# A change to a kernel

A Trainium2 kernel in raw Bass. Each change is traced through the code before it is run; then its result is given, and at the end why.

## The inputs

From the reference program:

~~~python
D_MODEL = 1024
BATCH = 1
SEQ = 512
DEPTH = 2
GRID_W = 64
CTX_LEN = 256
N_EVEN = (DEPTH + 1) // 2
N_ODD = DEPTH // 2
EPS = 1e-6
ML_HEADS = 4
ML_DK = 64
ML_DV = 128
ML_CHUNK = 64
SC_WIDTH = D_MODEL // 2
CONV_K = 3
HYB_SIZES = (ML_HEADS * ML_DK, ML_HEADS * ML_DK, ML_HEADS * ML_DV, ML_HEADS * ML_DV, 4 * ML_HEADS, SC_WIDTH, SC_WIDTH, SC_WIDTH)
HYB_IN = sum(HYB_SIZES)
HYB_OUT = ML_HEADS * ML_DV + SC_WIDTH
ATT_HEADS = 16
KV_HEADS = 4
HEAD_DIM = 64
ATT_IN = (ATT_HEADS + 2 * KV_HEADS) * HEAD_DIM
Q_BLOCK = 128
ROPE_THETA = 10000.0
MLP_HIDDEN = 4 * D_MODEL
MEM_LEN = 256
ROPE_THETA_2 = 500000.0
MLA_HEADS = 8
MLA_NOPE = 64
MLA_ROPE = 32
MLA_V = 64
MLA_Q_LORA = 384
MLA_KV_LORA = 256
DIFF_HEADS = 8
DIFF_D = 64
DIFF_ROT = DIFF_D // 4
MEM_HEADS = 4
MEM_HD = 128
N_BRANCH = 3
D_FF = 4 * D_MODEL
DEEPNORM_ALPHA = (2 * DEPTH) ** 0.25
DEEPNORM_BETA = (8 * DEPTH) ** -0.25
LN_EPS = 1e-5
MLA_OUT = MLA_HEADS * MLA_V
DIFF_QK = DIFF_HEADS * 2 * DIFF_D
def setup_inputs(seed=0):
    out = dict(first_inputs(seed))
    for name, value in second_inputs(seed + 1).items():
        if name != "x":
            out[name + "_2"] = value
    return out
def setup_inputs(seed=0):
    import zlib
    import numpy as np
    out = dict(_drawn_inputs(seed))
    spreads = {}
    factors = {'mlstm_norm_g': 5.931,
     'q_norm_g': 8.0,
     'k_norm_g': 8.0,
     'b_gate_2': 8.0,
     'mla_q_norm_2': 8.0,
     'mla_kv_norm_2': 8.0,
     'mla_w_uq_2': 3.527,
     'diff_lambda_2': 5.394,
     'diff_subln_2': 8.0}
    for name, (base, spread) in spreads.items():
        noise = np.random.default_rng([zlib.crc32(name.encode()), seed]).standard_normal(out[name].shape)
        drawn = base * np.exp(spread * noise) if base else spread * noise
        out[name] = __import__('jax').numpy.asarray(drawn.astype(out[name].dtype))
    for name, factor in factors.items():
        out[name] = (out[name] * factor).astype(out[name].dtype)
    return out
~~~

## The kernel

This version passes the check below. Parts that the changes do not touch are left out, as marked.

~~~python
from contextlib import ExitStack, contextmanager
# ... lines 2 to 8 stand in the diff
TOK = CTX + SEQ
HALF = TOK // 2
X0 = CTX
EPS, LN_EPS = 1e-6, 1e-5
# ... lines 13 to 17 left out
ADA_SLOTS = 3
WORDS = 1024
ALL_SEGS = ((0, HALF), (HALF, HALF))
X_SEGS = ((X0, SEQ),)
PARTS = ((0, CTX, 1), (X0, SEQ, 0))
class Count:
    def __init__(self, credit=0):
        self.base, self.k = credit, 0
    def next(self, n=1):
        self.k += n
        return self.base + self.k
# ... lines 29 to 33 left out
        self.scored, self.exps_done, self.maxima_ready, self.combined = Count(), Count(), Count(), Count()
        self.high_done, self.low_ready, self.raw_done, self.turned_ready = Count(), Count(), Count(), Count()
        self.operands_ready, self.values_ready = Count(), Count()
        self.output_done, self.roots_done, self.diag_ready, self.scaled = Count(), Count(), Count(), Count()
# ... lines 38 to 46 left out
    def __init__(self, done, entered, free=None):
        self.done, self.entered, self.free = done, entered, free
        self.at, self.count, self.uses = 0, Count(), [Count() for _ in range(4)]
    def take(self, pe):
        b = self.at % 4
        self.at += 1
        pe.wait_ge(self.free[b], self.uses[b].next())
        return b
    def look(self, eng):
        b = self.at % 4
        self.at += 1
        eng.wait_ge(self.done, self.count.next())
        return b
    def skip(self, n=1):
        self.at += n
        self.count.next(n)
@contextmanager
def repeat(eng, trips, tiles, n_tiles, counts=(), chain=None):
# ... lines 65 to 73 left out
    tiles.at = 0
# ... lines 75 to 86 left out
    tiles.at = 0
    for (c, s), (b, k) in zip(pairs, starts):
        c.base, c.k = b, k + trips * s
def build(nc, a, out, n_blocks, extra):
    with ExitStack() as ctx:
        def sb(name, shape, dt=F32):
            return ctx.enter_context(nc.sbuf_tensor(name, shape, dt))
        def sem(name):
            return ctx.enter_context(nc.semaphore(name))
        psum = ctx.enter_context(nc.psum_tensor("psum", [P, 8, 512], F32))
        X = sb("X", [P, KT, TOK])
        Hh, Hl = sb("Hh", [P, KT, TOK], F32R), sb("Hl", [P, KT, TOK], F32R)
        Gh, Gl = sb("Gh", [P, KT, TOK], F32R), sb("Gl", [P, KT, TOK], F32R)
        raw = sb("raw", [P, 2, WORDS])
        Wh, Wl = sb("Wh", [P, 2, WORDS], F32R), sb("Wl", [P, 2, WORDS], F32R)
        M = sb("M", [P, 4096])
        hand = sb("hand", [P, 2, 512])
        Ph, Pl = sb("Ph", [P, 2, 512], F32R), sb("Pl", [P, 2, 512], F32R)
        Qh, Ql = sb("Qh", [P, 512], F32R), sb("Ql", [P, 512], F32R)
        Kh, Kl = sb("Kh", [P, TOK], F32R), sb("Kl", [P, TOK], F32R)
        Vh, Vl = sb("Vh", [P, 6, P], F32R), sb("Vl", [P, 6, P], F32R)
        diag = sb("diag", [P, 4, P], F32R)
        S0, S1 = sb("S0", [P, 512]), sb("S1", [P, 512])
        tab = sb("tab", [P, 4 * SEQ])
        const = sb("const", [P, CONST_COLS])
        ident, ones, bones, rot0, rot1, rot2 = (const[:, i * P:(i + 1) * P] for i in range(6))
        groups_to_rows = const[:, 6 * P:6 * P + 2]
        onesr = sb("onesr", [P, P], F32R)
        vec = sb("vec", [P, NVEC])
        lvec = sb("lvec", [P, NLVEC])
        mod = sb("mod", [P, 12, KT, 2])
        sc = sb("sc", [P, 64])
        acol = sb("acol", [P, 2, 6, 4])
        silu = sb("silu", [P, KT, 32])
        ada_sum = sb("ada_sum", [P, 2, 2 * P])
        stage = sb("stage", [P, ADA_SLOTS, WORDS])
        soft = sb("soft", [P, 12])
# ... lines 124 to 129 left out
        tile_done = sem("tile_done")
        bank_free = [sem(f"bank_free{b}") for b in range(4)]
        acc_done, acc_free = sem("acc_done"), sem("acc_free")
        handed, hand_free = sem("handed"), sem("hand_free")
        v_chain, a_chain = sem("v_chain"), sem("a_chain")
        for_pe, for_act = sem("for_pe"), sem("for_act")
        loaded, layer_loaded, stored = sem("loaded"), sem("layer_loaded"), sem("stored")
        masks_loaded = sem("masks_loaded")
        ada_landed = [sem(f"ada_landed{s}") for s in range(4)]
        stage_landed = [sem(f"stage_landed{s}") for s in range(ADA_SLOTS)]
        ada_used, ada_summed = sem("ada_used"), sem("ada_summed")
        x_final, loops_entered = sem("x_final"), sem("loops_entered")
        layer_used, rows_done, sines = sem("layer_used"), sem("rows_done"), sem("sines")
        scored, exps_done, maxima_ready, combined = sem("scored"), sem("exps_done"), sem("maxima_ready"), sem("combined")
        high_done, low_ready, raw_done, turned_ready = sem("high_done"), sem("low_ready"), sem("raw_done"), sem("turned_ready")
        operands_ready, values_ready = sem("operands_ready"), sem("values_ready")
        output_done, roots_done, diag_ready, scaled = sem("output_done"), sem("roots_done"), sem("diag_ready"), sem("scaled")
        block = ctx.enter_context(nc.Block())
        ada_read = []
        names = dict(locals())
        pe_program(nc, block, names, n_blocks)
        @block.sync
        def _(sp):
            sp.dma_start(const[:], a["const"]).then_inc(loaded, 16)
            sp.dma_start(vec[:], a["vec"]).then_inc(loaded, 16)
            for dst, src in ((X[:, :, 0:CTX], a["ctxT"].rearrange("(k p) t -> p k t", p=P)),
                             (X[:, :, X0:TOK], a["xT"].rearrange("(k p) t -> p k t", p=P))):
                sp.dma_start(dst, src).then_inc(loaded, 16)
            for n in range(ADA_FIRST):
# ... lines 159 to 161 left out
                sp.dma_start(M[:, s * WORDS:(s + 1) * WORDS], a["ada"][n, :, :]).then_inc(ada_landed[s], 16)
# ... lines 163 to 186 left out
        def _(pool):
            pool.sem_inc(w_low, 2)
            with pool.Fori(0, n_blocks // 2) as i:
                for s in range(2):
                    pool.wait_ge(w_high, 2 * i + s + 1)
                    for q in range(4):
                        c = slice(q * WORDS // 4, (q + 1) * WORDS // 4)
                        last = pool.tensor_tensor(Wl[:, s, c], raw[:, s, c], Wh[:, s, c].bitcast(F32), ALU.subtract)
# ... lines 195 to 197 left out
VEC, LVEC = {}, {}
# ... lines 199 to 202 left out
    at = 0
# ... lines 204 to 207 left out
NVEC, NLVEC = VEC[None], LVEC[None]
# ... lines 209 to 228 left out
def act_program(nc, block, v, n_blocks, extra):
    X, M, hand, raw, Wh, psum, vec, lvec, sc, tab = (v[n] for n in ("X", "M", "hand", "raw", "Wh", "psum", "vec", "lvec", "sc", "tab"))
    S0, S1, D32 = v["S0"], v["S1"], v["D32"]
    handed, hand_free, a_chain, for_act = v["handed"], v["hand_free"], v["a_chain"], v["for_act"]
    @block.scalar
    def _(act):
        tiles = Tiles(v["tile_done"], v["loops_entered"])
# ... lines 236 to 238 left out
        def next_weights():
            s = blocks[0] % 2
            blocks[0] += 1
            act.wait_ge(v["w_landed"][s], landed[s].next(16))
            act.activation(Wh[:, s], raw[:, s], ACT.Copy).then_inc(v["w_high"], 1)
# ... lines 244 to 252 left out
        def from_bank(b, n, func, p=slice(0, P), **kw):
            give(psum[p, b, 0:n], func, n, p, **kw)
        def loop(trips, n_tiles, n_blocks, n_hand, n_wants, n_pv=0, more=()):
            assert n_blocks % 2 == 0 and n_hand % 2 == 0
            counts = [(landed[0], 8 * n_blocks), (landed[1], 8 * n_blocks), (given, n_hand), (wants, n_wants), (pv, n_pv)]
            return repeat(act, trips, tiles, n_tiles, counts + list(more))
        def used(n=1):
            for _ in range(n):
                b = tiles.look(act)
            next_weights()
            return b
# ... lines 264 to 307 left out
        def attend(nk, keys_per, scale, ahead=None):
# ... lines 309 to 318 left out
        def sums(*copies):
            act.wait_ge(v["acc_done"], pv.base + (pv.k + 2))
            for dst, src in copies:
                last = act.activation(S0[dst, :], src, ACT.Copy)
            last.then_inc(handed, 1)
# ... lines 324 to 334 left out
        norm(ALL_SEGS, squared=True)
# ... lines 336 to 383 left out
        norm(ALL_SEGS)
        shifted_rms(ALL_SEGS, 0, 1)
        mlp(ALL_SEGS)
        norm(ALL_SEGS)
# ... lines 388 to 407 stand in the diff
        shifted_rms(X_SEGS, 1, 1)
        mlp(X_SEGS)
        act.wait_ge(for_act, wants.next())
        act.dma_start(M[:, 0:512].bitcast(I32), v["a"]["pos"]).then_inc(v["layer_loaded"], 16)
        for j in range(2):
            for t in (2 * j + 1, 2 * j):
                act.wait_ge(for_act, wants.next())
                act.activation(tab[:, t * 512:(t + 1) * 512], S0[:], ACT.Sin).then_inc(v["sines"], 1)
        act.wait_ge(for_act, wants.next())
        act.dma_start(M[:, 0:2048].rearrange("p (k t) -> p k t", t=CTX),
# ... lines 418 to 424 stand in the diff
            act.wait_ge(v["layer_loaded"], 64 + 16 * l)
            second_act(act, v, tiles, used, give, from_bank, loop, norm, mlp, attend, sums, shifted_layer_norm, wants,
                       next_weights, diff_counts)
        last_weights()
def second_act(act, v, tiles, used, give, from_bank, loop, norm, mlp, attend, sums, shifted_layer_norm, wants,
               next_weights, diff_counts):
    lvec, sc, psum = v["lvec"], v["sc"], v["psum"]
# ... lines 432 to 441 left out
    for _ in range(6):
# ... lines 443 to 445 left out
        from_bank(tiles.look(act), SEQ, ACT.Sqrt, scale=1.0 / n, bias=sc[:, 60:61])
    with loop(4, 24, 2, 0, 0, 8):
        for _ in range(2):
# ... lines 449 to 456 left out
        for _ in range(2):
# ... lines 458 to 462 left out
    for m in range(KT):
        used()
    norm(X_SEGS, mean=True)
    shifted_layer_norm(LVEC["ln1_b"], True)
# ... lines 467 to 472 stand in the diff
    def halves(x):
        return x.rearrange("p (a t) -> p a t", t=CTX)
    def exps(n):
        s, j = n % 3, n % 2
        act.wait_ge(v["maxima_ready"], counts.maxima_ready.next())
        for c in range(2):
            last = act.activation(stage[:, s, c * SEQ:(c + 1) * SEQ], psum[:, 4 + 2 * j + c, :], ACT.Exp,
                                  bias=soft[:, 4 * j + c:4 * j + c + 1], accum_out=soft[:, 4 * j + 2 + c:4 * j + 3 + c])
        last.then_inc(v["exps_done"], 1)
    def take_raw(c, scale=1.0):
        b = tiles.look(act)
        act.activation(X[:, 2 * c:2 * c + 2, 0:CTX], halves(psum[:, b, :]), ACT.Copy, scale=scale).then_inc(v["raw_done"], 1)
        next_weights()
    def high_weights(qt):
        b = tiles.look(act)
        act.activation(Hh[:, qt // 2:KT:2, qt % 2 * P:(qt % 2 + 1) * P], psum[:, b, :].rearrange("p (a q) -> p a q", q=P),
                       ACT.Copy).then_inc(v["high_done"], 1)
# ... lines 490 to 492 left out
    def high_values(b):
        act.activation(Vh[:, 0:4, :], psum[:, b, :].rearrange("p (a d) -> p a d", d=P), ACT.Copy).then_inc(v["high_done"], 1)
    def output():
        b = tiles.look(act)
        act.activation(S0[:], psum[:, b, :], ACT.Copy)
        act.activation(S1[:], psum[:, b, :], ACT.Square).then_inc(v["output_done"], 1)
# ... lines 499 to 501 left out
    def high_output(head):
        act.wait_ge(v["scaled"], counts.scaled.next())
        act.activation(Gh[:, head, X0:TOK], S0[:], ACT.Copy).then_inc(v["high_done"], 1)
# ... lines 505 to 512 left out
        more, before = h < 7, h > 0
# ... lines 514 to 545 left out
def pe_program(nc, block, v, n_blocks):
    Hh, Hl, Gh, Gl, Wh, Wl = (v[n] for n in ("Hh", "Hl", "Gh", "Gl", "Wh", "Wl"))
    Ph, Pl, Qh, Ql, Kh, Kl, Vh, Vl = (v[n] for n in ("Ph", "Pl", "Qh", "Ql", "Kh", "Kl", "Vh", "Vl"))
    psum, S0, S1, M, tab, diag, onesr = (v[n] for n in ("psum", "S0", "S1", "M", "tab", "diag", "onesr"))
    ones, bones, ident, rot0, rot1, rot2 = (v[n] for n in ("ones", "bones", "ident", "rot0", "rot1", "rot2"))
    @block.tensor
    def _(pe):
        tiles = Tiles(v["tile_done"], v["loops_entered"], v["bank_free"])
        n_block, low, ready, acc = [0], Count(2), Count(), Count()
        p_slot = [0]
        def weights(width=P):
            s = n_block[0] % 2
            n_block[0] += 1
            pe.wait_ge(v["w_low"], low.next())
            return tuple(w[:, s].rearrange("p (k m) -> p k m", m=width) for w in (Wh, Wl))
        def loop(trips, n_tiles, n_blocks, n_ready, n_acc=0, more=()):
            return repeat(pe, trips, tiles, n_tiles, [(low, n_blocks), (ready, n_ready), (acc, n_acc)] + list(more))
        def wait_ready(n=1):
            pe.wait_ge(v["for_pe"], ready.next(n))
        def mm3(dst, a, b, first, last):
            pe.matmul(dst, a[0], b[0], start=first, stop=False)
            pe.matmul(dst, a[0], b[1], start=False, stop=False)
            return pe.matmul(dst, a[1], b[0], start=False, stop=last)
        def project(w, cols, act, t0, n, per_k=None, ks=range(KT), m=P):
# ... lines 570 to 575 left out
            mm.then_inc(v["tile_done"], 1)
        def project_tokens(w, cols, act_tile, token_tiles, ks=range(KT)):
# ... lines 578 to 583 left out
            mm.then_inc(v["tile_done"], 1)
        def exact(dst_rows, n, lhsT, rhs):
            b = tiles.take(pe)
            pe.matmul(psum[0:dst_rows, b, 0:n], lhsT, rhs, start=True, stop=True).then_inc(v["tile_done"], 1)
        H, G = (Hh, Hl), (Gh, Gl)
# ... lines 589 to 606 left out
        def attend(rows, nk, keys_per, accs, wait_acc=True, ahead=None):
# ... lines 608 to 612 left out
                              start=True, stop=True).then_inc(v["tile_done"], 1)
# ... lines 614 to 621 left out
                          stop=True).then_inc(v["tile_done"], 1)
# ... lines 623 to 643 left out
        silu, ada_sum = v["silu"], v["ada_sum"]
# ... lines 645 to 666 left out
                    mm.then_inc(v["tile_done"], 1)
# ... lines 668 to 674 left out
            mm.then_inc(v["tile_done"], 1)
# ... lines 676 to 687 left out
        for t0, n in ALL_SEGS:
# ... lines 689 to 694 left out
            mm.then_inc(v["tile_done"], 1)
        pe.wait_ge(v["rows_done"], 2)
        point = 0
        for h in range(ML_HEADS):
# ... lines 699 to 710 left out
            for group, g0, n in ((0, 0, CTX), (1, X0, SEQ)):
# ... lines 712 to 730 left out
                for kt, dirs in steps + ((None, ""),):
                    if kt is not None:
                        b = tiles.take(pe)
                        keys = slice(kt * P, (kt + 1) * P)
                        mm3(psum[:, b, 0:n], (Kh[0:64, keys], Kl[0:64, keys]), (q7[0][:, g0:g0 + n], q7[1][:, g0:g0 + n]),
                            True, True).then_inc(v["tile_done"], 1)
# ... lines 737 to 752 left out
        for m in range(KT):
            w = weights()
            for t0, n in ALL_SEGS:
                project(w, slice(0, P), G, t0, n)
        stats(ALL_SEGS)
        wait_ready(2 * KT)
# ... lines 759 to 787 stand in the diff
            project(w, slice(0, P), G, X0, SEQ)
        stats(X_SEGS)
# ... lines 790 to 796 stand in the diff
            wait_ready(KT)
            for m in range(6):
                w = weights()
                project(w, slice(0, P), H, X0, SEQ)
# ... lines 801 to 808 left out
            with loop(4, 24, 2, 2 * 7, 1):
                for e in range(2):
# ... lines 811 to 815 left out
                    for k in range(3):
                        mm = mm3(psum[0:96, b, :], (uq[0][:, k], uq[1][:, k]), cq[k], k == 0, k == 2)
                    mm.then_inc(v["tile_done"], 1)
# ... lines 819 to 822 left out
                    mm.then_inc(v["tile_done"], 1)
# ... lines 824 to 843 left out
            branch(2, (weights, project, wait_ready), H, G, True)
            for m in range(KT):
                w = weights()
                project(w, slice(0, P), G, X0, SEQ, per_k=1 if m == 0 else 0)
            stats(X_SEGS, mean=True)
# ... lines 849 to 854 stand in the diff
    ones, ident, rot2 = v["ones"], v["ident"], v["rot2"]
    def scores(n):
        j, q = n % 2, slice(n % 4 * P, (n % 4 + 1) * P)
        pe.wait_ge(v["exps_done"], counts.exps_done.next())
        for i, (x, y) in enumerate(((Qh, Kh), (Qh, Kl), (Ql, Kh))):
            for c in range(2):
                rows = slice(64 * c, 64 * c + 64)
                mm = pe.matmul(psum[:, 4 + 2 * j + c, :], x[rows, q], y[rows, 0:SEQ], start=i == 0, stop=i == 2)
                if i == 2:
                    mm.then_inc(v["scored"], 1)
    def turned_weights(n):
        b = tiles.take(pe)
        pe.wait_ge(v["combined"], counts.combined.next())
        for kt in range(4):
            mm = pe.transpose(psum[:, b, kt * P:(kt + 1) * P], stage[:, n % 3, kt * P:(kt + 1) * P], ident)
        mm.then_inc(v["tile_done"], 1)
# ... lines 871 to 873 left out
    def turned_values():
        b = tiles.take(pe)
        pe.wait_ge(v["raw_done"], counts.raw_done.next())
        for tt in range(4):
            mm = pe.transpose(psum[:, b, tt * P:(tt + 1) * P], X[:, 6 + tt // 2, tt % 2 * P:(tt % 2 + 1) * P], ident)
        mm.then_inc(v["tile_done"], 1)
# ... lines 880 to 883 left out
        dst = psum[:, b, :].rearrange("p (a t) -> p a t", a=2)
        for kt in range(4):
            mm = mm3(dst, (Vh[:, kt, :], Vl[:, kt, :]), tuple(x[:, 2 * kt:2 * kt + 2, 0:CTX] for x in (Hh, Hl)), kt == 0, kt == 3)
        mm.then_inc(v["tile_done"], 1)
    def square_sums():
        b = tiles.take(pe)
        pe.wait_ge(v["output_done"], counts.output_done.next())
        for qt in range(4):
            mm = pe.matmul(psum[:, b, qt:qt + 1], S1[:, qt * P:(qt + 1) * P], ones[:, 0:1], start=True, stop=True)
        mm.then_inc(v["tile_done"], 1)
    def spread_roots():
        pe.wait_ge(v["diag_ready"], counts.diag_ready.next())
        exact(P, SEQ, ones, hand[:, 0, :])
# ... lines 897 to 905 left out
        more, before = h < 7, h > 0
# ... lines 907 to 934 left out
    weights, project, wait_ready = tools
    for m in range(0, KT, 2 if paired else 1):
        for _ in range(2 if paired else 1):
# ... lines 938 to 946 left out
def dve_program(nc, block, v, a, out):
    X, M, tab, hand, psum, S0, S1 = (v[n] for n in ("X", "M", "tab", "hand", "psum", "S0", "S1"))
    Hh, Hl, Gh, Gl, Kh, Kl, Qh, Ql, Vh, Vl, Ph, Pl = (v[n] for n in ("Hh", "Hl", "Gh", "Gl", "Kh", "Kl", "Qh", "Ql", "Vh", "Vl", "Ph", "Pl"))
    vec, lvec, mod, sc, ident, ones, diag, acol = (v[n] for n in ("vec", "lvec", "mod", "sc", "ident", "ones", "diag", "acol"))
    D32, selh, masks, arow = v["D32"], v["selh"], v["masks"], v["arow"]
    chain_sem = v["v_chain"]
    @block.vector
    def _(dve):
        tiles = Tiles(v["tile_done"], v["loops_entered"])
# ... lines 956 to 958 left out
        def do(ins):
            ins.then_inc(chain_sem, 1)
            dve.wait_ge(chain_sem, chain.next())
        def tt(dst, x, y, op):
            do(dve.tensor_tensor(dst, x, y, op))
        def ts(dst, x, s0, op0, s1=None, op1=None):
            do(dve.tensor_scalar(dst, x, s0, s1, op0, op1) if op1 else dve.tensor_scalar(dst, x, s0, None, op0))
        def stt(dst, x, s, y, op0, op1):
            do(dve.scalar_tensor_tensor(out=dst, in0=x, scalar=s, in1=y, op0=op0, op1=op1))
        def cp(dst, x):
            do(dve.tensor_copy(dst, x))
        def split(hi, lo, x):
            cp(hi, x)
            tt(lo, x, hi.bitcast(F32), ALU.subtract)
# ... lines 973 to 975 left out
        def take(n, p=slice(0, P)):
            dve.wait_ge(v["handed"], took.next())
            s = slot[0] % 2
            slot[0] += 1
            return hand[p, s, 0:n]
        def give_back():
            dve.sem_inc(v["hand_free"], 1)
        def look():
            b = tiles.look(dve)
            return b
        def free(b):
            dve.sem_inc(v["bank_free"][b], 1)
        def for_pe():
            dve.sem_inc(v["for_pe"], 1)
        def for_act():
            dve.sem_inc(v["for_act"], 1)
        def loop(trips, n_tiles, n_hand, n_pv=0, links=512, more=()):
            return repeat(dve, trips, tiles, n_tiles, [(took, n_hand), (pv, n_pv)] + list(more), (chain_sem, chain, links))
        def rstd_of(dst, n, p=slice(0, P)):
            do(dve.reciprocal(dst, take(n, p)))
            give_back()
        def bank_rstd(dst, n):
            b = look()
            rstd_of(dst, n)
            free(b)
# ... lines 1001 to 1011 left out
        def rms(segs, layer, which, summed=False):
            shift, scale = (0, 1) if which == 0 else (3, 4)
            T = (tab[:, 0:SEQ], tab[:, SEQ:2 * SEQ])
# ... lines 1015 to 1035 left out
        def layer_norm(gcol, bcol, to_h):
# ... lines 1037 to 1057 left out
            T = lambda k: M[:, k * SEQ:(k + 1) * SEQ]
# ... lines 1059 to 1103 left out
        def attend(nk, keys_per, ahead=None):
# ... lines 1105 to 1139 left out
        def heads_of_64(tile):
            reciprocal_sums()
            tt(S1[0:64, :], psum[0:64, 4, :], S0[0:64, :], ALU.mult)
            tt(S1[64:128, :], psum[0:64, 5, :], S0[64:128, :], ALU.mult)
            dve.sem_inc(v["acc_free"], 1)
            split_to(Gh[:, tile, X0:TOK], Gl[:, tile, X0:TOK], S1[:])
        def ones_in_v():
            do(dve.memset(Vh[:, :, 64:128].bitcast(F32), 1.0))
            do(dve.memset(Vl[:, :, 64:128].bitcast(F32), 0.0))
        def values(b, dst, n_tiles, width):
            split(Vh[:, dst:dst + n_tiles, 0:width], Vl[:, dst:dst + n_tiles, 0:width],
                  psum[:, b, 0:n_tiles * width].rearrange("p (a d) -> p a d", d=width))
            free(b)
# ... lines 1153 to 1191 left out
        rms(ALL_SEGS, 0, 0, summed=True)
        t0, f = tab[0:4, 0:TOK], tab[0:4, TOK:2 * TOK]
# ... lines 1194 to 1230 left out
        for h in range(ML_HEADS):
# ... lines 1232 to 1248 left out
            for group, g0, n in ((0, 0, CTX), (1, X0, SEQ)):
# ... lines 1250 to 1268 left out
                T = tab[:, 0:n]
# ... lines 1270 to 1330 left out
        add_gated(ALL_SEGS, 2)
        rms(ALL_SEGS, 0, 1)
        mlp(ALL_SEGS, 5)
# ... lines 1334 to 1386 stand in the diff
        mlp(X_SEGS, 6 + 5)
        for_act()
        dve.wait_ge(v["layer_loaded"], 32)
# ... lines 1390 to 1407 left out
        dve.wait_ge(v["layer_loaded"], 48)
        for k in range(KT):
            half = M[:, k * CTX:(k + 1) * CTX]
# ... lines 1411 to 1418 stand in the diff
            for j in range(2):
                tt(sc[0:64, 16 + j:17 + j], lvec[0:64, lam + 2 * j:lam + 2 * j + 1], lvec[0:64, lam + 2 * j + 1:lam + 2 * j + 2], ALU.mult)
            for_pe()
# ... lines 1422 to 1452 left out
            T, R = M[:, 5 * SEQ:6 * SEQ], (M[:, 6 * SEQ:7 * SEQ], M[:, 7 * SEQ:8 * SEQ])
# ... lines 1454 to 1504 left out
            with loop(2, 18, 4, 4) as i:
                for e in range(2):
# ... lines 1507 to 1518 left out
                    dve.sem_inc(v["acc_free"], 1)
# ... lines 1520 to 1528 left out
            layer_norm(LVEC["ln1_g"], LVEC["ln1_b"], True)
            ts(X[:, :, X0:TOK], X[:, :, X0:TOK], ALPHA, ALU.mult)
            mlp(X_SEGS, None)
# ... lines 1532 to 1537 stand in the diff
    def halves(x):
        return x.rearrange("p (a t) -> p a t", t=CTX)
    sinD, cosD = (halves(x) for x in tables)
    turned = X[:, 4:6, 0:CTX]
    diag = v["hand"][:, 0, :].rearrange("p (b q) -> p b q", q=P)
    def maxima(n):
        j = n % 2
        dve.wait_ge(v["scored"], counts.scored.next(2))
        dve.tensor_reduce(soft[:, 4 * j:4 * j + 2], psum[:, 4 + 2 * j:6 + 2 * j, :], AXX, ALU.max,
                          negate=True).then_inc(v["maxima_ready"], 1)
    def combine(n):
# ... lines 1549 to 1557 left out
    def high():
        dve.wait_ge(v["high_done"], counts.high_done.next())
    def low_weights(qt, b):
        high()
        at = (slice(None), slice(qt // 2, KT, 2), slice(qt % 2 * P, (qt % 2 + 1) * P))
        tt(Hl[at], psum[:, b, :].rearrange("p (a q) -> p a q", q=P), Hh[at].bitcast(F32), ALU.subtract)
        free(b)
        if qt == 3:
            dve.sem_inc(v["low_ready"], 1)
    def raw_taken(b):
        dve.wait_ge(v["raw_done"], counts.raw_done.next())
        free(b)
# ... lines 1570 to 1580 left out
    def low_values(b):
        high()
        tt(Vl[:, 0:4, :], psum[:, b, :].rearrange("p (a d) -> p a d", d=P), Vh[:, 0:4, :].bitcast(F32), ALU.subtract)
        free(b)
        dve.sem_inc(v["values_ready"], 1)
# ... lines 1586 to 1596 left out
    def low_output(head):
        high()
        tt(Gl[:, head, X0:TOK], S0[:], Gh[:, head, X0:TOK].bitcast(F32), ALU.subtract)
# ... lines 1600 to 1657 left out
def weight_blocks(w):
    import numpy as np
    def block(m, cols, rows=slice(None), width=P):
        part = m[rows, cols:cols + width]
        return part.reshape(-1, P, width).transpose(1, 0, 2).reshape(P, -1)
    def joined(*cols):
        return block(np.concatenate(cols, axis=1), 0)
# ... lines 1665 to 1684 left out
    for m in range(KT):
        yield block(w["hyb_w_out"][0], m * P)
    yield from mlp(w["mlp_w1"][0], w["mlp_w2"][0])
# ... lines 1688 to 1698 stand in the diff
    for l in range(2):
        w_in, wb = w["w_in_2"][l], w["w_branch_2"][l]
        for t in range(5):
# ... lines 1702 to 1806 left out
~~~

## The check

Each version is built for the chip and then run in the instruction-level simulator with its race detector on. The run must end, and the outputs must be finite and agree with the reference within bounds. A version can fail by a data race, a semaphore race, a deadlock, NaN or inf, wrong values, a read of memory that it has not written, or a refusal by the build. The simulator fills memory that was never written with NaN and refuses most reads of bytes that still belong to an earlier tile.

## Change 1, to the kernel above

~~~diff
--- before.py
+++ after.py
@@ -2,7 +2,7 @@
 import concourse.bass as bass
 from concourse import mybir
 F32, F32R, I32 = mybir.dt.float32, mybir.dt.float32r, mybir.dt.int32
-ACT, ALU, AXX = mybir.ActivationFunctionType, mybir.AluOpType, mybir.AxisListType.X
+ACT, ALU, AXX, AXXY = mybir.ActivationFunctionType, mybir.AluOpType, mybir.AxisListType.X, mybir.AxisListType.XY
 P = 128
 D, KT = 1024, 8
 CTX, SEQ = 256, 512
@@ -388,20 +388,8 @@
         shifted_rms(ALL_SEGS, 1, 0)
         act.wait_ge(for_act, wants.next())
         act.dma_start(M[:, 0:1024], v["a"]["axial"]).then_inc(v["layer_loaded"], 16)
-        with loop(4, 68, 4, 4, 0, 24):
-            used(2)
-            used()
-            used()
-            for _ in range(2):
-                from_bank(tiles.look(act), HALF, ACT.Sqrt, scale=1.0 / 64, bias=sc[:, 60:61])
-            for _ in range(2):
-                from_bank(tiles.look(act), SEQ, ACT.Sqrt, scale=1.0 / 64, bias=sc[:, 60:61])
-            used()
-            tiles.skip(3)
-            for qt in range(2):
-                for _ in range(2):
-                    attend(6, 2, 64 ** -0.5)
-                sums((slice(0, 64), psum[64:128, 4, :]), (slice(64, 128), psum[64:128, 5, :]))
+        diff_counts = DiffCounts()
+        attention_act(act, v, tiles, next_weights, diff_counts)
         for m in range(KT):
             used()
         norm(X_SEGS)
@@ -418,7 +406,6 @@
                       v["a"]["memT"].rearrange("(k p) t -> p k t", p=P)).then_inc(v["layer_loaded"], 16)
         act.wait_ge(v["layer_loaded"], 48)
         act.sem_inc(v["exps_done"], 2)
-        diff_counts = DiffCounts()
         with loop(2, SECOND_TILES, 162, 192 - 104 - 8, 2 + 2 * KT, 40, diff_counts.per_layer("act")) as l:
             act.wait_ge(v["layer_used"], 1 + l)
             act.dma_start(lvec[:], v["a"]["lvec"][l, :, :]).then_inc(v["layer_loaded"], 16)
@@ -467,6 +454,120 @@
     mlp(X_SEGS)
     norm(X_SEGS, mean=True)
     shifted_layer_norm(LVEC["ln2_b"], False)
+def attention_views(v):
+    flat = v["stage"].rearrange("p s c -> p (s c)")
+    exps = [flat[:, 1536 * s:1536 * (s + 1)] for s in range(2)]
+    k32, k2 = v["tab"][:, 0:TOK], v["tab"][:, TOK:2 * TOK]
+    M = v["M"]
+    q_raw, q_sq = ([M[:, (t + j) * SEQ:(t + j + 1) * SEQ] for j in range(2)] for t in (2, 4))
+    v_raw = M[:, 6 * SEQ:6 * SEQ + TOK]
+    soft = v["ada_sum"][:, 0, :]
+    root_q = [[soft[:, 20 + 16 * p + 8 * t:28 + 16 * p + 8 * t] for t in range(2)] for p in range(2)]
+    return exps, k32, k2, q_raw, q_sq, v_raw, soft[:, 12:14], soft[:, 14:16], soft[:, 16:18], soft[:, 52:66], root_q
+def key_rows(wide, narrow, i, qt):
+    q = slice(qt % 2 * P, (qt % 2 + 1) * P)
+    return wide[:, 4 * i:4 * i + 4, q] if i < 2 else narrow[:].rearrange("p k (a q) -> p (k a) q", a=2)[:, :, q]
+def attention_act(act, v, tiles, next_weights, counts):
+    psum, vec = v["psum"], v["vec"]
+    Gh, Ph, Kh, Qh, Vh = (v[n] for n in ("Gh", "Ph", "Kh", "Qh", "Vh"))
+    exp, k32, k2, q_raw, q_sq, v_raw, neg, bias, total, roots, root_q = attention_views(v)
+    def exps(g, u):
+        act.wait_ge(v["maxima_ready"], counts.maxima_ready.next())
+        t, qt = u // 4, u % 4
+        for a in range(2):
+            e = exp[u % 2][:, TOK * a:TOK * (a + 1)].rearrange("p (c k) -> p c k", c=2)
+            act.activation(e, psum[:, 4 + 2 * a:6 + 2 * a, 0:HALF], ACT.Exp, scale=root_q[g % 2][t][:, 2 * qt + a:2 * qt + a + 1],
+                           bias=bias[:, a:a + 1], accum_out=total[:, a:a + 1]).then_inc(v["exps_done"], 1)
+    def high_weights(u):
+        for i in range(3):
+            b = tiles.look(act)
+            act.activation(key_rows(Gh, Ph, i, u % 4), psum[:, b, :].rearrange("p (k q) -> p k q", q=P),
+                           ACT.Copy).then_inc(v["high_done"], 1)
+    def high_output(g, t, half):
+        b = tiles.look(act)
+        mine, q = slice(64 * (g % 2), 64 * (g % 2) + 64), slice(X0 + 256 * half, X0 + 256 * half + 256)
+        for a in range(2):
+            act.activation(Gh[64 * a:64 * a + 64, 2 * g + t, q], psum[mine, b, 256 * a:256 * a + 256],
+                           ACT.Copy).then_inc(v["high_done"], 1)
+    def keys():
+        for j in range(2):
+            b = tiles.look(act)
+            c = slice(j * HALF, (j + 1) * HALF)
+            act.activation(k32[:, c], psum[:, b, 0:HALF], ACT.Copy)
+            act.activation(k2[:, c], psum[:, b, 0:HALF], ACT.Square).then_inc(v["raw_done"], 1)
+        next_weights()
+    def queries(t):
+        b = tiles.look(act)
+        act.activation(q_raw[t], psum[:, b, :], ACT.Copy, scale=vec[:, VEC["qg"]:VEC["qg"] + 1])
+        act.activation(q_sq[t], psum[:, b, :], ACT.Square).then_inc(v["raw_done"], 1)
+        next_weights()
+    def values():
+        for j in range(2):
+            b = tiles.look(act)
+            act.activation(v_raw[:, j * HALF:(j + 1) * HALF], psum[:, b, 0:HALF], ACT.Copy).then_inc(v["raw_done"], 1)
+        next_weights()
+    def root(n):
+        b = tiles.look(act)
+        act.activation(roots[:, 0:n], psum[:, b, 0:n], ACT.Sqrt, scale=1.0 / 64, bias=v["sc"][:, 60:61]).then_inc(v["roots_done"], 1)
+    def high_keys():
+        act.activation(Kh[:], k32, ACT.Copy).then_inc(v["high_done"], 1)
+    def high_queries(t):
+        act.activation(Qh[:], q_raw[t], ACT.Copy).then_inc(v["high_done"], 1)
+    def high_values():
+        for c, n in ((0, 4), (4, 2)):
+            b = tiles.look(act)
+            act.activation(Vh[:, c:c + n, :], psum[:, b, 0:n * P].rearrange("p (k d) -> p k d", d=P), ACT.Copy).then_inc(v["high_done"], 1)
+    keys()
+    queries(0)
+    root(14)
+    tiles.skip(2)
+    queries(1)
+    values()
+    tiles.skip(2)
+    root(8)
+    act.wait_ge(v["turned_ready"], counts.turned_ready.next())
+    high_keys()
+    high_queries(0)
+    high_values()
+    for g in range(4):
+        more = g < 3
+        for u in range(8):
+            exps(g, u)
+            if u == 3:
+                high_queries(1)
+            if u == 7 and more:
+                high_keys()
+                high_queries(0)
+            if u % 2:
+                if u > 1:
+                    high_output(g, (u - 3) // 4, (u - 3) // 2 % 2)
+                elif g > 0:
+                    high_output(g - 1, 1, 1)
+            if g or u:
+                high_weights(u - 1)
+            if u == 0:
+                tiles.skip(1)
+                if more:
+                    keys()
+            if u == 1 and g == 2:
+                high_values()
+            if more:
+                if u == 2:
+                    queries(0)
+                if u == 3:
+                    root(14)
+                if u == 4:
+                    tiles.skip(2)
+                    queries(1)
+                if u == 5:
+                    tiles.skip(1)
+                if u == 6:
+                    tiles.skip(1)
+                    root(8)
+                    if g == 1:
+                        values()
+    high_weights(7)
+    high_output(3, 1, 1)
 def diff_act(act, v, tiles, next_weights, counts):
     psum, X, stage, soft, S0, S1 = (v[n] for n in ("psum", "X", "stage", "soft", "S0", "S1"))
     Hh, Gh, Kh, Qh, Vh = (v[n] for n in ("Hh", "Gh", "Kh", "Qh", "Vh"))
@@ -759,29 +860,8 @@
         mlp(ALL_SEGS)
         stats(ALL_SEGS)
         wait_ready(2 * KT)
-        q_raw, q_sq = ([M[:, (t + j) * SEQ:(t + j + 1) * SEQ] for j in range(2)] for t in (2, 4))
-        with loop(4, 68, 4, 36, 2):
-            w = weights()
-            for t0, n in ALL_SEGS:
-                project(w, slice(0, P), H, t0, n)
-            for _ in range(2):
-                w = weights()
-                project(w, slice(0, P), H, X0, SEQ)
-            wait_ready()
-            for j in range(2):
-                exact(P, HALF, bones, tab[:, TOK + j * HALF:TOK + (j + 1) * HALF])
-            for sq in q_sq:
-                wait_ready()
-                exact(P, SEQ, bones, sq)
-            w = weights()
-            project_tokens(w, slice(0, 64), h_tokens, range(6))
-            for x in (tab[:, X0:TOK], *q_raw):
-                wait_ready()
-                exact(P, SEQ, rot0, x)
-            for qt in range(2):
-                wait_ready()
-                for a in range(2):
-                    attend(slice(64 * a, 64 * a + 64), 6, 2, (4 + a,), a == 0)
+        diff_counts = DiffCounts()
+        attention_pe(pe, v, tiles, weights, project, mm3, exact, diff_counts)
         wait_ready()
         for m in range(KT):
             w = weights()
@@ -790,7 +870,6 @@
         wait_ready(KT)
         mlp(X_SEGS)
         wait_ready()
-        diff_counts = DiffCounts()
         with loop(2, SECOND_TILES, 162, SECOND_READY, 4 + 4, diff_counts.per_layer("pe")):
             wait_ready()
             exact(P, 2, ones[0:64, :], v["sc"][0:64, 16:18])
@@ -849,6 +928,126 @@
             wait_ready(KT)
             mlp(X_SEGS)
             stats(X_SEGS, mean=True)
+def attention_pe(pe, v, tiles, weights, project, mm3, exact, counts):
+    psum, hand, ident, ones, bones, rot0 = (v[n] for n in ("psum", "hand", "ident", "ones", "bones", "rot0"))
+    H, G, Ph, Pl = (v["Hh"], v["Hl"]), (v["Gh"], v["Gl"]), v["Ph"], v["Pl"]
+    Qh, Ql, Kh, Kl, Vh, Vl = (v[n] for n in ("Qh", "Ql", "Kh", "Kl", "Vh", "Vl"))
+    exp, k32, k2, q_raw, q_sq, v_raw = attention_views(v)[:6]
+    def scores(g, u):
+        q = slice(u % 4 * P, (u % 4 + 1) * P)
+        if g or u:
+            pe.wait_ge(v["exps_done"], counts.exps_done.next(2))
+        if u % 4 == 0:
+            pe.wait_ge(v["operands_ready"], counts.operands_ready.next())
+        for c in range(2):
+            k = slice(c * HALF, (c + 1) * HALF)
+            for i, (x, y) in enumerate(((Qh, Kh), (Qh, Kl), (Ql, Kh))):
+                for a in range(2):
+                    rows = slice(64 * a, 64 * a + 64)
+                    mm = pe.matmul(psum[:, 4 + 2 * a + c, 0:HALF], x[rows, q], y[rows, k], start=i == 0, stop=i == 2)
+                    if i == 2:
+                        mm.then_inc(v["scored"], 1)
+    def turned_weights(u):
+        for i in range(3):
+            b = tiles.take(pe)
+            if i == 0:
+                pe.wait_ge(v["combined"], counts.combined.next(2))
+            for k in range(2):
+                for a in range(2):
+                    at = TOK * a + (2 * i + k) * P
+                    mm = pe.transpose(psum[:, b, (2 * k + a) * P:(2 * k + a + 1) * P], exp[u % 2][:, at:at + P], ident)
+            mm.then_inc(v["tile_done"], 1)
+    def output(first_of_values):
+        b = tiles.take(pe)
+        pe.wait_ge(v["low_ready"], counts.low_ready.next(2))
+        if first_of_values:
+            pe.wait_ge(v["values_ready"], counts.values_ready.next())
+        dst = psum[:, b, :].rearrange("p (a q) -> p a q", a=2)
+        for kt in range(6):
+            w = [g[:, 2 * kt:2 * kt + 2, 0:CTX] if kt < 4 else p[:, kt - 4, :].rearrange("p (a q) -> p a q", a=2)
+                 for g, p in zip(G, (Ph, Pl))]
+            mm = mm3(dst, (Vh[:, kt, :], Vl[:, kt, :]), w, kt == 0, kt == 5)
+        mm.then_inc(v["tile_done"], 1)
+    def keys():
+        w = weights()
+        for t0, n in ALL_SEGS:
+            project(w, slice(0, P), H, t0, n)
+    def queries():
+        project(weights(), slice(0, P), H, X0, SEQ)
+    def square_sums(t):
+        b = tiles.take(pe)
+        pe.wait_ge(v["raw_done"], counts.raw_done.next(3 if t == 0 else 1))
+        at = 0
+        if t == 0:
+            for tt in range(6):
+                pe.matmul(psum[:, b, at:at + 1], k2[:, tt * P:(tt + 1) * P], bones[:, 0:1], start=True, stop=True)
+                at += 1
+        for qt in range(4):
+            mm = pe.matmul(psum[:, b, at:at + 2], q_sq[t][:, qt * P:(qt + 1) * P], bones[:, 0:P:64], start=True, stop=True)
+            at += 2
+        mm.then_inc(v["tile_done"], 1)
+    def spread_roots():
+        pe.wait_ge(v["diag_ready"], counts.diag_ready.next())
+        flat = hand[:].rearrange("p s c -> p (s c)")
+        for j in range(2):
+            exact(P, HALF, ones, flat[:, j * HALF:(j + 1) * HALF])
+    def rotated_keys():
+        pe.wait_ge(v["scaled"], counts.scaled.next())
+        exact(P, SEQ, rot0, k32[:, X0:TOK])
+    def rotated_queries(t):
+        exact(P, SEQ, rot0, q_raw[t])
+    def turned_values():
+        pe.wait_ge(v["raw_done"], counts.raw_done.next(2))
+        for c, n in ((0, 4), (4, 2)):
+            b = tiles.take(pe)
+            for i in range(n):
+                mm = pe.transpose(psum[:, b, i * P:(i + 1) * P], v_raw[:, (c + i) * P:(c + i + 1) * P], ident)
+            mm.then_inc(v["tile_done"], 1)
+    keys()
+    queries()
+    square_sums(0)
+    spread_roots()
+    queries()
+    keys()
+    rotated_keys()
+    rotated_queries(0)
+    square_sums(1)
+    turned_values()
+    for g in range(4):
+        more = g < 3
+        for u in range(8):
+            scores(g, u)
+            if u % 2:
+                if u > 1:
+                    output(u == 3 and g % 2 == 0)
+                elif g > 0:
+                    output(False)
+            if g or u:
+                turned_weights(u - 1)
+            if u == 0:
+                rotated_queries(1)
+                if more:
+                    keys()
+            if u == 1 and g == 2:
+                turned_values()
+            if more:
+                if u == 2:
+                    queries()
+                if u == 3:
+                    square_sums(0)
+                if u == 4:
+                    spread_roots()
+                    queries()
+                if u == 5:
+                    rotated_keys()
+                if u == 6:
+                    rotated_queries(0)
+                    square_sums(1)
+                    if g == 1:
+                        keys()
+    counts.exps_done.next(2)
+    turned_weights(7)
+    output(False)
 def diff_pe(pe, v, tiles, weights, project, mm3, exact, counts):
     psum, X, stage, S1, hand = (v[n] for n in ("psum", "X", "stage", "S1", "hand"))
     Hh, Hl, Qh, Ql, Kh, Kl, Vh, Vl = (v[n] for n in ("Hh", "Hl", "Qh", "Ql", "Kh", "Kl", "Vh", "Vl"))
@@ -1334,53 +1533,8 @@
         rms(ALL_SEGS, 1, 0)
         for_act()
         dve.wait_ge(v["layer_loaded"], 16)
-        cosA, sinA = M[:, 0:SEQ], M[:, SEQ:2 * SEQ]
-        q_raw, q_sq = ([M[:, (t + j) * SEQ:(t + j + 1) * SEQ] for j in range(2)] for t in (2, 4))
-        ones_in_v()
-        with loop(4, 68, 30, 24, links=544) as g:
-            k32, k2 = tab[:, 0:TOK], tab[:, TOK:2 * TOK]
-            for t0_, n in ALL_SEGS:
-                b = look()
-                cp(k32[:, t0_:t0_ + n], psum[:, b, 0:n])
-                free(b)
-            tt(k2, k32, k32, ALU.mult)
-            for_pe()
-            for x, sq in zip(q_raw, q_sq):
-                b = look()
-                cp(x, psum[:, b, :])
-                free(b)
-                tt(sq, x, x, ALU.mult)
-                for_pe()
-            for j in range(2):
-                bank_rstd((S0, S1)[j][:, 0:HALF], HALF)
-            for j, (t0_, n) in enumerate(ALL_SEGS):
-                kk = k32[:, t0_:t0_ + n]
-                stt(kk, kk, vec[:, VEC["kg"]:VEC["kg"] + 1], (S0, S1)[j][:, 0:n], ALU.mult, ALU.mult)
-            for_pe()
-            for x, sq in zip(q_raw, q_sq):
-                bank_rstd(sq, SEQ)
-                stt(x, x, vec[:, VEC["qg"]:VEC["qg"] + 1], sq, ALU.mult, ALU.mult)
-                for_pe()
-            values(look(), 0, 6, 64)
-            def turn(x):
-                b = look()
-                tt(S0[:], psum[:, b, :], sinA, ALU.mult)
-                free(b)
-                tt(x, x, cosA, ALU.mult)
-                tt(x, x, S0[:], ALU.add)
-            turn(k32[:, X0:TOK])
-            split(Kh[:], Kl[:], k32)
-            turn(q_raw[0])
-            split(Qh[:], Ql[:], q_raw[0])
-            for_pe()
-            turn(q_raw[1])
-            attend(6, 2)
-            attend(6, 2)
-            split(Qh[:], Ql[:], q_raw[1])
-            for_pe()
-            attend(6, 2, lambda: heads_of_64(2 * g))
-            attend(6, 2)
-            heads_of_64(2 * g + 1)
+        diff_counts = DiffCounts()
+        attention_dve(dve, v, look, free, do, tt, ts, stt, diff_counts)
         for_pe()
         add_gated(X_SEGS, 6 + 2)
         rms(X_SEGS, 1, 1)
@@ -1411,8 +1565,7 @@
             split(Gh[:, k, 0:CTX], Gl[:, k, 0:CTX], half)
         for_pe()
         dve.sem_inc(v["layer_used"], 1)
-        diff_counts = DiffCounts()
-        diff_counts.exps_done = Count(2)
+        diff_counts.exps_done.next(2)
         with loop(2, SECOND_TILES, 192 + 4 + 2 * KT - 72, 8 * 4 + 4 * 2, links=8192, more=diff_counts.per_layer("dve")) as l:
             dve.wait_ge(v["layer_loaded"], 64 + 16 * l)
             lam = LVEC["lam"]
@@ -1532,6 +1685,139 @@
             layer_norm(LVEC["ln2_g"], LVEC["ln2_b"], False)
             dve.sem_inc(v["layer_used"], 1)
         finish()
+def attention_dve(dve, v, look, free, do, tt, ts, stt, counts):
+    psum, vec, S0, ident, M = (v[n] for n in ("psum", "vec", "S0", "ident", "M"))
+    Gh, Gl, Ph, Pl, Kh, Kl, Qh, Ql, Vh, Vl = (v[n] for n in ("Gh", "Gl", "Ph", "Pl", "Kh", "Kl", "Qh", "Ql", "Vh", "Vl"))
+    exp, k32, k2, q_raw, q_sq, v_raw, neg, bias, total, roots, root_q = attention_views(v)
+    cosA, sinA = M[:, 0:SEQ], M[:, SEQ:2 * SEQ]
+    diag = v["hand"][:].rearrange("p s c -> p (s c)")[:, 0:TOK].rearrange("p (b q) -> p b q", q=P)
+    def maxima(g, u):
+        t, qt = u // 4, u % 4
+        dve.wait_ge(v["scored"], counts.scored.next(4))
+        for a in range(2):
+            do(dve.tensor_reduce(neg[:, a:a + 1], psum[:, 4 + 2 * a:6 + 2 * a, 0:HALF], AXXY, ALU.max, negate=True))
+        tt(bias, neg, root_q[g % 2][t][:, 2 * qt:2 * qt + 2], ALU.mult)
+        dve.sem_inc(v["maxima_ready"], 1)
+    def combine(u):
+        dve.wait_ge(v["exps_done"], counts.exps_done.next(2))
+        do(dve.reciprocal(total, total))
+        for a in range(2):
+            e = exp[u % 2][:, TOK * a:TOK * (a + 1)]
+            ts(e, e, total[:, a:a + 1], ALU.mult)
+            dve.sem_inc(v["combined"], 1)
+    def high(n=1):
+        dve.wait_ge(v["high_done"], counts.high_done.next(n))
+    def low_weights(u):
+        for i in range(3):
+            b = look()
+            high()
+            tt(key_rows(Gl, Pl, i, u % 4), psum[:, b, :].rearrange("p (k q) -> p k q", q=P),
+               key_rows(Gh, Ph, i, u % 4).bitcast(F32), ALU.subtract)
+            free(b)
+        dve.sem_inc(v["low_ready"], 1)
+    def low_output(g, t, half):
+        b = look()
+        mine, q = slice(64 * (g % 2), 64 * (g % 2) + 64), slice(X0 + 256 * half, X0 + 256 * half + 256)
+        high(2)
+        for a in range(2):
+            rows = slice(64 * a, 64 * a + 64)
+            tt(Gl[rows, 2 * g + t, q], psum[mine, b, 256 * a:256 * a + 256], Gh[rows, 2 * g + t, q].bitcast(F32), ALU.subtract)
+        free(b)
+    def raw_taken(n=1):
+        for _ in range(n):
+            b = look()
+            dve.wait_ge(v["raw_done"], counts.raw_done.next())
+            free(b)
+    def inverse_roots(g, t):
+        b = look()
+        dve.wait_ge(v["roots_done"], counts.roots_done.next())
+        free(b)
+        n = 14 if t == 0 else 8
+        do(dve.reciprocal(roots[:, 0:n], roots[:, 0:n]))
+        ts(root_q[g % 2][t], roots[:, n - 8:n], 64 ** -0.5, ALU.mult)
+        if t == 0:
+            dve.tensor_tensor(diag, ident.unsqueeze(1).broadcast_to([P, 6, P]), roots[:, 0:6].unsqueeze(2).broadcast_to([P, 6, P]),
+                              ALU.mult).then_inc(v["diag_ready"], 1)
+    def scale_keys():
+        for j in range(2):
+            b = look()
+            k = k32[:, j * HALF:(j + 1) * HALF]
+            stt(k, k, vec[:, VEC["kg"]:VEC["kg"] + 1], psum[:, b, 0:HALF], ALU.mult, ALU.mult)
+            free(b)
+        dve.sem_inc(v["scaled"], 1)
+    def turn(x):
+        b = look()
+        tt(S0[:], psum[:, b, :], sinA, ALU.mult)
+        free(b)
+        tt(x, x, cosA, ALU.mult)
+        tt(x, x, S0[:], ALU.add)
+    def low_keys():
+        high()
+        tt(Kl[:], k32, Kh[:].bitcast(F32), ALU.subtract)
+    def low_queries(t):
+        high()
+        tt(Ql[:], q_raw[t], Qh[:].bitcast(F32), ALU.subtract)
+        dve.sem_inc(v["operands_ready"], 1)
+    def low_values():
+        for c, n in ((0, 4), (4, 2)):
+            b = look()
+            high()
+            tt(Vl[:, c:c + n, :], psum[:, b, 0:n * P].rearrange("p (k d) -> p k d", d=P), Vh[:, c:c + n, :].bitcast(F32), ALU.subtract)
+            free(b)
+        dve.sem_inc(v["values_ready"], 1)
+    raw_taken(2)
+    raw_taken()
+    inverse_roots(0, 0)
+    scale_keys()
+    raw_taken()
+    raw_taken(2)
+    turn(k32[:, X0:TOK])
+    turn(q_raw[0])
+    dve.sem_inc(v["turned_ready"], 1)
+    inverse_roots(0, 1)
+    low_keys()
+    low_queries(0)
+    low_values()
+    for g in range(4):
+        more = g < 3
+        for u in range(8):
+            maxima(g, u)
+            combine(u)
+            if u == 3:
+                low_queries(1)
+            if u == 7 and more:
+                low_keys()
+                low_queries(0)
+            if u % 2:
+                if u > 1:
+                    low_output(g, (u - 3) // 4, (u - 3) // 2 % 2)
+                elif g > 0:
+                    low_output(g - 1, 1, 1)
+            if g or u:
+                low_weights(u - 1)
+            if u == 0:
+                turn(q_raw[1])
+                if more:
+                    raw_taken(2)
+            if u == 1 and g == 2:
+                low_values()
+            if more:
+                if u == 2:
+                    raw_taken()
+                if u == 3:
+                    inverse_roots(g + 1, 0)
+                if u == 4:
+                    scale_keys()
+                    raw_taken()
+                if u == 5:
+                    turn(k32[:, X0:TOK])
+                if u == 6:
+                    turn(q_raw[0])
+                    inverse_roots(g + 1, 1)
+                    if g == 1:
+                        raw_taken(2)
+    low_weights(7)
+    low_output(3, 1, 1)
 def diff_dve(dve, v, look, free, do, tt, ts, stt, tables, neg_lam, gain, counts):
     psum, X, stage, soft, S0, ident = (v[n] for n in ("psum", "X", "stage", "soft", "S0", "ident"))
     Hh, Hl, Gh, Gl, Kh, Kl, Qh, Ql, Vh, Vl = (v[n] for n in ("Hh", "Hl", "Gh", "Gl", "Kh", "Kl", "Qh", "Ql", "Vh", "Vl"))
@@ -1688,11 +1974,11 @@
     att = w["att_w_in"][0]
     for g in range(4):
         k = att[:, 1024 + 64 * g:1088 + 64 * g]
-        val = att[:, 1280 + 64 * g:1344 + 64 * g]
         yield joined(k, k)
         for t in range(2):
             yield block(att, 256 * g + P * t)
-        yield joined(val, np.zeros_like(val))
+        if g % 2 == 0:
+            yield block(att, 1280 + 64 * g)
     for m in range(KT):
         yield block(w["att_w_out"][0], m * P)
     yield from mlp(w["mlp_w1"][1], w["mlp_w2"][1])
~~~

### Trace

1. Hunks in order.
- Imports add `AXXY`.
- ACT: the four-trip `loop(4, 68, ...)` becomes `attention_act`, and `diff_counts = DiffCounts()` moves ahead of it.
- New `attention_views`: exps in `stage`, keys in `tab`, queries and values in `M`, statistics in `ada_sum`. `key_rows` maps weights onto `Gh/Gl[:, :, 0:CTX]` and `Ph/Pl`.
- PE: `attention_pe` uses PSUM banks 4-7 for scores, tiles in banks 0-3, and the semaphores of the later differential attention.
- DVE: `attention_dve`; `ones_in_v()` is dropped there; `exps_done = Count(2)` becomes `.next(2)`.
- Host: value blocks are 128 wide and come only for even g.

2. Do the weight blocks match? The host yields k, q0, q1, v for g=0 and g=2, and k, q0, q1 for g=1 and g=3, which is 14. PE takes keys, queries, queries, keys in the prologue, then 3, 4 and 3 in trips 0, 1 and 2: 14 in the same order. ACT calls `next_weights()` 4+3+4+3 = 14 times. The parity stays even, 7 per slot.

3. Do the tiles agree? The PE prologue takes 2+1+1+2+1+2+1+1+1+2 = 14, and ACT and DVE count 14 with the skips. Trips take 35, 41, 41 and 29, and the tail takes 4. The sum is 164. DVE frees each tile once.

4. Can scores overwrite unread banks? `scores(g, u)` waits for `exps_done` 2 per unit, skipped only at (0,0). ACT reads after `maxima_ready`, and DVE reads after four `scored`. Heads a=0 and a=1 use banks 4,5 and 6,7, so the two row tiles never share a bank. On a transposed tile, DVE waits `high()` before it reads the bank ACT reads. No collision there.

5. Exp buffers: `exps(g,u)` writes `exp[u % 2]`. Its last reader is `turned_weights(u-2)`, whose three tiles ACT looked at in `high_weights` one step earlier. `total`, `neg` and `bias` are reused only after `combine(u)` waited for the exps, and the next `maxima_ready` follows that. The flat view is 2 x 1536 = 3072 columns, all of `stage`.

6. Weights: qt=2 lands on the bytes of qt=0. At u=3 PE issues `output` first, and ACT does `high_output` (a look at that tile) before `high_weights(2)`; DVE likewise. `low_ready`: the output at u=3 needs 2, given in steps 1 and 2; g=1,u=1 needs 8, and `low_weights(7)` at u=0 gives it. The sixteenth output needs 32, given.

7. `Vh` is rewritten at g=2,u=1, after the last output of g=1 was looked at. `values_ready` is waited at 1 and 2. Vh columns 0-63 hold group g and 64-127 hold g+1, matching `mine`. Operands in PSUM and SBUF start in different quadrants, but the two-SBUF-input hang of the Trainium skill's VectorE page concerns two SBUF tensors, so it does not apply.

8. Raw data: `raw_done` reaches 6 in the prologue, then 10, 16 and 20. PE waits 3, 4, 6, 9, 10, 13, 14, 16, 19, 20; DVE also ends at 20. ACT rewrites `q_raw[1]` at u=4 after `maxima_ready` of u=4, which follows `low_queries(1)`. `k32` is rewritten at u=0 after `low_keys` of u=7. `operands_ready`: 1+4+3 = 8 increments, 8 waits.

9. Arithmetic: `bones[:, 0:P:64]` gives one sum per head, the columns are 2*qt+a, and `root_q` reads the same order. The key root is spread by `ones` times the diagonal in `hand`. Bias is minus the raw maximum times the same scale. The formula holds. `roots[:, 0:6]` is still read by the diagonal op, but ACT's `root(8)` comes after PE waited `diag_ready`.

10. The semaphores outlive this attention, and the same objects serve the loop that follows. Each waiter's own count must start where the semaphore stands. `exps_done`: 64 increments, then `act.sem_inc(v["exps_done"], 2)` gives 66. PE ends at 64 through its trailing `next(2)`; DVE reaches 64 and then 66 through `.next(2)`. PE's first two waits are for 65 and 66, as the old 1 and 2.

11. The rest: `scored` 128 on DVE, `maxima_ready` 32 on ACT, `combined` 64 on PE, `high_done` on DVE, `diag_ready` 4 on PE, `roots_done` 8 on DVE, `turned_ready` 1 on ACT. These agree where the later waiter is the same engine. Who waits for `turned_ready` later is left out.

12. `scaled`: DVE's `scale_keys` ends with `dve.sem_inc(v["scaled"], 1)`, once in the prologue and once in trips 0-2, so 4. The waiter here is PE, `pe.wait_ge(v["scaled"], counts.scaled.next())`. Who waits in the later attention? The ACT line is printed: `act.wait_ge(v["scaled"], counts.scaled.next())` in `high_output(head)`. Does `attention_act` advance ACT's `scaled`? Its only counters are `maxima_ready` and `turned_ready`. ACT's object therefore enters the loop at 0 while the semaphore stands at 4.

13. Followed through: ACT's first `high_output` waits for 1 and passes at once; its n-th wait asks n while n-1 scalings already leave 4+n-1. The wait never holds ACT back for the scaling it belongs to. The next line reads `S0[:]` into `Gh[:, head, X0:TOK]`, and DVE multiplies `S0` after the roots are spread; `low_output` reads that same `S0`. ACT would only be ordered by some other wait between. The printed code shows `output()` writing `S0` and `high_output` having only this wait. The placement within a step is left out, so a `maxima_ready` wait between could still hide it.

14. Could `per_layer("act")` mend the offset? It gives strides per trip in `repeat`, which keeps the starting `k`. The 4 is not a stride, and no printed line adds it on ACT.

15. Dropped `ones_in_v()`: the later loop overwrites `Vh[:, 0:4, :]` in its first layer, so a second layer needs the ones written again inside the loop. The call itself is left out. `v["stage"].rearrange` on a handle is in the documented style.

16. Weighing: the new attention closes in tiles, banks and values. The fault that stands is ACT's `scaled` count, 4 behind at the differential attention. It leaves ACT's read of `S0` unordered with DVE's scaling write. The race detector should report that before wrong values are compared. The forecast is a data race, with some doubt from the unprinted schedule.

Verdict before the run: it fails with a data race (chance of passing: 22 in 100).

### Result

The version failed with a data race.

~~~text
RaceCondition: Single-core race (core 0)
WRITE(S0) without proper synchronization with prior op READ(S0) which is Activation instruction #977, but this WRITE is only synchronized with Activation instructions through #974.
Prior Instruction I-14289 : ACT Activation wait:S[scaled]>=R[Activation_tmp_14286] out=[dt.float32r@Gh_set+256:[[6144, 128], [1, 512]]] in=[dt.float32@S0_set:[[512, 128], [1, 512]], 0, 1, 0] func=ActivationFunctionType.Copy  update:S[high_done]++1
Current Instruction I-22116 : DVE TensorScalarPtr wait:S[tile_done]>=R[DVE_tmp_22113] out=[dt.float32@S0_set:[[512, 128], [1, 512]]] in=[dt.float32@S0_set:[[512, 128], [1, 512]], dt.float32@sc_set+19:[[64, 128], [1, 1]], dt.float32@psum_set+512:[[4096, 128], [1, 512]]] op0=AluOpType.mult reverse0=False op1=AluOpType.mult reverse1=False apply_transpose=False is_tensor_scalar_addr=False is_scalar_tensor_tensor=True is_tensor_tensor_scan=False negate_second_output=False  update:S[v_chain]++1
~~~

## Trying a fix

Step 12 found it. I-14289 is ACT's `high_output` read of `S0`, instruction #977, whose `scaled` wait is four counts low. I-22116 is DVE's `S0` multiply in the later differential attention, ordered only behind ACT's #974. Crediting ACT's counter with the four earlier increments restores the order.

~~~diff
--- before.py
+++ after.py
@@ -569,4 +569,5 @@
     high_weights(7)
     high_output(3, 1, 1)
+    counts.scaled.next(4)
 def diff_act(act, v, tiles, next_weights, counts):
     psum, X, stage, soft, S0, S1 = (v[n] for n in ("psum", "X", "stage", "soft", "S0", "S1"))
~~~

ACT enters the differential attention with `scaled` at 4, so its first wait asks for 5 and orders the read of `S0` after DVE's multiply. The other printed counters close at equal totals, `high_done` at 144 and `raw_done` at 20 among them. The later waiter of `turned_ready` is likely ACT but is left out, and wrong values hidden behind the race remain possible. A pass is more likely than not. Chance of passing: 80 in 100.

The patched version passed the check.

The run confirms that four counts on ACT's `scaled` counter end the reported race and that no second fault fails this check; the patched version was not run on a chip. The patch cures the fault: the wait again names its own scaling. It gives up nothing of the change. The credit is a fixed 4, tied to the calls of `scale_keys`. The run does not show which engine waits for `turned_ready` later; the try marked that as likely ACT.

## Why change 1 failed

A wait for at least a count orders a read after an increment only if the count cannot be reached without that increment. ACT's private counter started 4 below the semaphore with no credit intended, so the wait could pass before the scaling of its own head. The rule comes from the code and the message; the Trainium skill's overview adds that engines synchronize only through semaphores. Before change 1 nothing printed raised `scaled` ahead of that loop. A chip is exposed too: `Gh` may take unscaled or partly scaled data. `low_output` subtracts that `Gh` from `S0`, so part of the error may cancel; how large an error would remain was not measured.

The trace in hindsight. The forecast was right. Steps 12 and 13 decided it, and both hold. Step 10 states its rule too strictly: a counter may start below the semaphore where the difference is an intended credit, as PE's does at 64 against 66; its counts hold. Recounted: 164 tiles, 14 weight blocks, 64 plus 2 `exps_done`, 20 `raw_done`, 32 `low_ready` and 4 `scaled` all agree. The result settles step 13's doubt, whether another wait hides the race: none does. Step 14 rests on the left-out body of `per_layer`, step 15 partly on a left-out call of `ones_in_v()`, and step 11 leaves the later waiter of `turned_ready` open. The patched version leaves `turned_ready` and `ones_in_v()` untouched and passes, so neither made this check fail.

To carry over. When a new phase reuses a semaphore of a later one, compare its value at the hand-over with the private counter of each engine that waits on it later, not only with that of the engine that waits in the new phase. Any difference must be a credit that the later phase intends.
